# A change to a kernel

A Trainium2 kernel in raw Bass. Each change is traced through the code before it is run; then its result is given, and at the end why.

## The inputs

From the reference program:

~~~python
D_MODEL = 2048
BATCH = 1
SEQ = 128
DEPTH = 1
DEC_BATCH = 1
DEC_SEQ = 256
PAST_LEN = 128
GRID_W = 64
HEAD_DIM = 128
Q_BLOCK = 128
EPS = 1e-6
ROPE_THETA = 10000.0
DA_HEADS = 4
DA_DH = HEAD_DIM // 2
LRU_WIDTH = 512
LRU_BLOCKS = 4
LRU_BS = LRU_WIDTH // LRU_BLOCKS
LRU_C = 8.0
CONV_W = 4
CONV_LEFT = 2
NA_HEADS = 4
NA_ROWS = 8
NA_COLS = 16
GQA_Q_HEADS = 4
GQA_KV_HEADS = 2
IN_SPLITS = (DA_HEADS * HEAD_DIM, DA_HEADS * HEAD_DIM, DA_HEADS * HEAD_DIM,
             LRU_WIDTH, LRU_WIDTH,
             NA_HEADS * HEAD_DIM, NA_HEADS * HEAD_DIM, NA_HEADS * HEAD_DIM,
             GQA_Q_HEADS * HEAD_DIM, GQA_KV_HEADS * HEAD_DIM, GQA_KV_HEADS * HEAD_DIM)
IN_WIDTH = sum(IN_SPLITS)
MIX_WIDTH = DA_HEADS * HEAD_DIM + LRU_WIDTH + NA_HEADS * HEAD_DIM + GQA_Q_HEADS * HEAD_DIM
FFN_HIDDEN = ((8 * D_MODEL // 3 + 255) // 256) * 256
kernel_name = "hybrid_diffusion_parallel_heads_step"
~~~

The reference program's inputs, by name, type and shape:

~~~text
x_prompt: float32 [1, 128, 2048]
x_sample: float32 [1, 256, 2048]
cache_diff_kv: float32 [1, 1, 2, 128, 4, 128]
state_rglru: float32 [1, 1, 2, 512]
cache_na_kv: float32 [1, 1, 2, 128, 4, 128]
cache_gqa_kv: float32 [1, 1, 2, 128, 2, 128]
c: float32 [1, 2048]
c_ctx: float32 [2048]
w_mod: float32 [1, 2048, 12288]
b_mod: float32 [1, 12288]
norm_g: float32 [1, 4, 2048]
w_in: float32 [1, 2048, 5120]
diff_lambda_w: float32 [1, 4, 64]
lru_conv_w: float32 [1, 4, 512]
lru_conv_b: float32 [1, 512]
lru_gate_w: float32 [1, 2, 2, 4, 128, 128]
lru_gate_b: float32 [1, 2, 2, 512]
lru_lambda: float32 [1, 2, 512]
na_rpb: float32 [1, 4, 15, 31]
gqa_qk_g: float32 [1, 2, 128]
w_out: float32 [1, 2048, 2048]
w_ffn_in: float32 [1, 2048, 11264]
w_ffn_out: float32 [1, 5632, 2048]
~~~

## The kernel

This version passes the check below. Parts that the changes do not touch are left out, as marked.

~~~python
from contextlib import ExitStack
import numpy as np
import concourse.bass as bass
from concourse import mybir
F32 = mybir.dt.float32
F32R = mybir.dt.float32r
ALU = mybir.AluOpType
ACT = mybir.ActivationFunctionType
AX_X = mybir.AxisListType.X
P = 128
D = 2048
CTX, LAT = 128, 256
TB = (CTX + LAT) // P
T = CTX + LAT
KD = D // P
NC = 512
KG = 4
HD = 128
IN_W = 5120
IN_N = IN_W // NC
FFN = 5632
FFN_N = FFN // NC
FK = FFN // P
MOD_N = 6 * D // NC
# ... lines 25 to 29 left out
RAW = 6
RING = 2
HK = KG // 2
KH = KD // 2
KG2 = FK // KG
EARLY = 4
IN_STEPS = IN_N * KG
OUT_N = D // NC
# ... lines 38 to 47 stand in the diff
    return (s % EARLY, s // EARLY) if s < EARLY * KG else (s // KG, s % KG)
def step_key(s):
    if s < IN_STEPS:
        return ("in",) + in_step(s)
    if s < STEPS:
        return ("out", s % OUT_N, OUT_KG[(s - IN_STEPS) // OUT_N])
    return ("up", 0, 0)
def mod_tiles(s):
    if s < 2:
        return 0, []
    if s < EARLY:
        return FINE + s - 2, [0, 1, 2, 3]
    m, first = 4 + s // 2, s % 2 * 2
    return (m, [first, first + 1]) if m < len(MOD_K0) else (0, [])
def tile_plan():
# ... lines 63 to 69 stand in the diff
            plan.append(("gate", f - GATE_F, 0))
    plan += [("down", n, q) for n in range(D // NC) for q in range(KG2)]
    return plan
PLAN = tile_plan()
N_TILES = len(PLAN)
TILE = {key: t for t, key in enumerate(PLAN)}
GEMM_NO, MOD_NO = {}, {}
# ... lines 77 to 83 stand in the diff
    early = {("fine", m, j) for m in (2, 3) for j in range(2)} | {("mod", m, kg) for m in (4, 5) for kg in range(KG)}
    freed = {t: t for t in range(N_TILES)}
    freed[TILE[step_key(0)]] = TILE["fine", 3, 1] + 0.5
    held, slot, use, prior = {}, [], [], []
    for t, key in enumerate(PLAN):
        open_to = range(RAW + EXTRA) if key in early else range(RAW)
        s = min(open_to, key=lambda j: (freed[held[j][-1]] if j in held else -1, -j if key in early else j))
        prior.append(held[s][-1] if s in held else None)
        held.setdefault(s, []).append(t)
        slot.append(s)
        use.append(len(held[s]))
    return slot, use, prior
SLOT, USE, PRIOR = tile_slots()
SH_M, SC_M, G_M, SH_F, SC_F, G_F = (KD * j for j in range(6))
HEADS = [("D", h) for h in range(4)] + [("A", h) for h in range(4)] + [("C", h) for h in range(4)]
# ... lines 99 to 102 left out
def attention_gaps():
# ... lines 104 to 108 left out
    for hd, (kind, h) in enumerate(HEADS):
# ... lines 110 to 113 left out
        for tb in range(TB):
# ... lines 115 to 118 left out
        if hd + 1 < len(HEADS):
            if HEADS[hd + 1] not in (("D", 1), ("D", 3)):
# ... lines 121 to 125 left out
    for h in range(4):
        conv[TB * IN_STEPS + h] = ("D", h)
        conv[TB * IN_STEPS + 18 + h] = ("A", h)
    return {g: [task[1:] for task in sorted(tasks)] for g, tasks in gaps.items()}, conv
# ... lines 130 to 136 left out
CONV_NO = {_key: _i for _i, (_g, _key) in enumerate(sorted(CONV.items()))}
A_SCALE = {TB * IN_STEPS + 14 + _h: _h for _h in range(4)}
K_SLOT = [0, 0, 1, 1] + [hd % 2 for hd in range(4, 12)]
# ... lines 140 to 145 left out
def build(nc, wst, xt_d, x_p, x_s, cdiff, cna, cgqa, c, c_ctx, lam_w, gate_w, na_rpb, qk_g, par_d, tables_d,
          y_p, y_s, o_diff, o_state, o_na, o_gqa):
    silu_d = nc.dram_tensor("silu_rows", (2 * KD, P), F32, kind="Internal").ap()
    rpb_pad = nc.dram_tensor("rpb_pad", (GRID_W, 4 * NA_RHO * PADW), F32, kind="Internal").ap()
    base = (nc.sbuf_base + 31) // 32 * 32
    X0 = 0
    RW0 = X0 + TB * D * 4
    HI0 = RW0 + RAW * KG * NC * 4
    H0 = HI0 + RING * KG * NC * 4
    U0 = H0 + 2 * KD * T * 4
    P0 = U0 + FK * T * 4
    def at(name, shape, off, dt=F32):
        return nc.alloc_sbuf_tensor_at(name, shape, dt, offset=base + off)
    x_sb = at("x_sb", [P, TB, D], X0)
    xT = at("xT", [P, KD, T], X0)
    slot = lambda name, s: at(name, [P, XW], X0 + s * XW * 4)
    XP, XC, BGT, GT, GG = (slot(n, s) for s, n in enumerate(("lru_xp", "lru_xc", "lru_bg", "lru_gt", "lru_gg")))
# ... lines 163 to 166 left out
    gbc = at("gbc", [P, 2, HD], X0 + 20480)
    lamw = at("lamw", [P, 4, 64], X0 + 21504)
    tables = at("tables", [P, 448], X0 + 22784)
    junk = [at(f"junk{s}", [P, P], X0 + 23040 + 512 * s) for s in range(3)]
    kT = [at(f"kT{s}", [P, 512], X0 + s * 2048) for s in range(2)]
    qT = [at(f"qT{s}", [P, T], X0 + 4096 + s * 1536) for s in range(2)]
# ... lines 173 to 179 stand in the diff
    raw_at = [at(f"raw{s}", [P, KG, NC], RW0 + s * KG * NC * 4) for s in range(RAW)]
    raw_at += [at(f"raw_x{s}", [P, KG, NC], off) for s, off in enumerate((U0 + 26112, U0 + 34304, U0 + 59392))]
    whi = at("whi", [P, 2 * RING, HK * NC], HI0, F32R)
    wlo = at("wlo", [P, 2 * RAW, HK * NC], RW0, F32R)
    h_hi = at("h_hi", [P, KD, T], H0, F32R)
# ... lines 185 to 187 left out
    y2 = at("y2", [P, TB, D], H0 + KD * T * 4)
    ppad = at("ppad", [GRID_W, 4 * NA_RHO, PADW], U0 + 43008)
    rbs = at("rbs", [P, T], U0 + 24576)
    sq = at("sq", [P, KD, T], U0)
    xnT = at("xnT", [P, KD, T], U0 + 12288)
    ysq = at("ysq", [P, 4 * TB, NC], U0 + 12288)
    dump = at("dump", [P, 2 * TB, D // 2], H0)
    ysd = at("ysd", [P, TB, NC], U0)
    gate_sb = at("gate_sb", [P, 2, NC], U0 + 8192)
    diag_b = at("diag_b", [P, KG, P], U0 + 43008)
    dg3 = at("dg3", [P, TB, P], U0 + 12288)
    dsel = at("dsel", [P, TB, P], U0 + 13824)
    rows1 = at("rows1", [2 * KD, P], U0 + 57344)
    silu = at("silu", [P, 2, 2, KD], U0 + 58368)
    U = at("U", [P, IN_N, TB, NC], U0)
    pool_t = at("pool_t", [P, 768], U0 + 61440)
    gw = [at(f"gw{s}", [P, 4, P], off) for s, off in enumerate((U0 + 64512, U0 + 43008))]
    y1 = [at(f"y1_{n}", [P, TB, NC], off) for n, off in enumerate((U0, U0 + 61440, U0 + 6144, U0 + 36864))]
    y1p = y1[0:3] + [at("y1p_3", [P, TB, NC], X0 + 16384)]
    h3T = at("h3T", [P, FK, T], U0)
# ... lines 208 to 213 stand in the diff
    modc = at("modc", [P, 96, 2], P0 + 2048)
    stat = at("stat", [P, 2 * KD + 30], P0 + 2816)
    modrow = at("modrow", [P, NC], P0 + 3072)
    diag = at("diag", [P, KG, P], P0 + 3072)
    smalls = at("smalls", [P, 184], P0 + 5120)
# ... lines 219 to 233 left out
    with ExitStack() as ctx:
        ps = [ctx.enter_context(nc.psum_tensor(f"ps{b}", [P, NC], F32)) for b in range(8)]
        sem = lambda name: ctx.enter_context(nc.semaphore(name))
        raw_in = [sem(f"raw_in{s}") for s in range(RAW + EXTRA)]
        w_hi, w_lo, w_used, m_used = sem("w_hi"), sem("w_lo"), sem("w_used"), sem("m_used")
        par_in, rows_in, tab_in = sem("par_in"), sem("rows_in"), sem("tab_in")
        x_in = [sem(f"x_in{q}") for q in range(4)]
        xp_zero = sem("xp_zero")
        sp_a, sp_e = sem("sp_a"), sem("sp_e")
        rb_ok, xr_ok = sem("rb_ok"), sem("xr_ok")
        silu_t, stat_ok = sem("silu_t"), sem("stat_ok")
        sq_done, rs_done, xn_done = sem("sq_done"), sem("rs_done"), sem("xn_done")
        sq_sum, ms_ps, ms_ok, dg3_ok, rb_ps = sem("sq_sum"), sem("ms_ps"), sem("ms_ok"), sem("dg3_ok"), sem("rb_ps")
        xt_ps, xs_ok = sem("xt_ps"), sem("xs_ok")
        h_f, h_hs, h_ls = sem("h_f"), sem("h_hs"), sem("h_ls")
        stat_z, mod_row, mod_tr = sem("stat_z"), sem("mod_row"), sem("mod_tr")
        mod_col, acc_ps, part_a, part_d, u_done, y_done = (sem(n) for n in ("mod_col", "acc_ps", "part_a", "part_d", "u_done", "y_done"))
        l_setup, gw_in = sem("l_setup"), [sem(f"gw_in{s}") for s in range(2)]
        l_tr, l_xp, l_xc = sem("l_tr"), sem("l_xp"), sem("l_xc")
        l_gate, l_tanh, l_q, l_a, l_tq = sem("l_gate"), sem("l_tanh"), sem("l_q"), sem("l_a"), sem("l_tq")
        l_s, l_mu = sem("l_s"), sem("l_mu")
        l_g1, l_g2, l_gg, l_y = sem("l_g1"), sem("l_g2"), sem("l_gg"), sem("l_y")
        dch, pch = sem("dch"), sem("pch")
        rpb_w, bias_in, bias_ok, nd_sq = sem("rpb_w"), sem("bias_in"), sem("bias_ok"), sem("nd_sq")
        kvd_in, kva_in, kvc_in = sem("kvd_in"), sem("kva_in"), sem("kvc_in")
        lam_p, lam_e, lam_ok = sem("lam_p"), sem("lam_e"), sem("lam_ok")
        rope_ok, mb_hi, mb_lo = sem("rope_ok"), sem("mb_hi"), sem("mb_lo")
        st_t, st_cp = sem("st_t"), sem("st_cp")
        sc_ps, mx, ex, pr = sem("sc_ps"), sem("mx"), sem("ex"), sem("pr")
        t_ps, t_cp, pv_ps, o_ev = sem("t_ps"), sem("t_cp"), sem("pv_ps"), sem("o_ev")
        rc_ok, ss_ok, ra_ok, oa_sc = sem("rc_ok"), sem("ss_ok"), sem("ra_ok"), sem("oa_sc")
        cv_ps, cv_hi, cv_lo = sem("cv_ps"), sem("cv_hi"), sem("cv_lo")
        dg_ok, g_ps, y_part, y_add, y_cp, y_g = (sem(n) for n in ("dg_ok", "g_ps", "y_part", "y_add", "y_cp", "y_g"))
        y_sq, o_ps, x1_ok, x1_in = sem("y_sq"), sem("o_ps"), sem("x1_ok"), sem("x1_in")
        out_st, gate_ok = sem("out_st"), sem("gate_ok")
        s_tanh, s_silu, h3_ok = sem("s_tanh"), sem("s_silu"), sem("h3_ok")
# ... lines 270 to 275 stand in the diff
            return U[:, col // NC, tb, col % NC:col % NC + w]
        def u3(col, w):
            return U[:, col // NC, :, col % NC:col % NC + w]
        def width(tb):
            return P if tb == 0 else 3 * P
        def keys(tb):
            return slice(0, P) if tb == 0 else slice(P, 4 * P)
        def vblocks(kind, h, tb):
            col = {"A": AV + h * HD, "C": CV + h * HD, "D": DV + h // 2 * HD}[kind]
            if tb == 0:
                return [u1(0, col, HD)]
            hk = h if kind != "D" else h // 2
            cache = {"A": kvA, "C": kvC, "D": kvD}[kind][:, 1, hk * HD:(hk + 1) * HD]
# ... lines 289 to 291 left out
        KBASE = {"A": 0, "C": 8, "D": 12}
        QCOL = {"A": AQ, "C": CQ, "D": DQ}
# ... lines 294 to 302 left out
        def raw_of(t):
            return raw_at[SLOT[t]]
        def used(*key):
            return 2 * GEMM_NO[TILE[key]] + 2
# ... lines 307 to 314 left out
        for st in range(STEPS):
            if st < EARLY * KG or st >= IN_STEPS or st % KG == KG - 1:
# ... lines 317 to 320 left out
        def _(sp):
            sp.dma_start(par[:, :, :], par_d).then_inc(par_in, 16)
            for q in range(4):
                sp.dma_start(xT[:, KG * q:KG * q + KG, :], xt_d[:, KG * q:KG * q + KG, :]).then_inc(x_in[q], 16)
            for t in range(N_TILES):
                last = PRIOR[t]
                if last is not None:
                    if last in GEMM_NO:
# ... lines 329 to 334 stand in the diff
                    i = GATES_AT[PLAN[t]]
                    if i == 1:
                        sp.wait_ge(rpb_w, 80)
                    if i >= 2:
                        sp.wait_ge(l_gate, 4 * i - 4)
                    sp.dma_start(gw[i % 2][:, :, :], gate_w.rearrange("a d g n c e -> (a n) c (d g) e")[i]).then_inc(gw_in[i % 2], 16)
                sp.dma_start(raw_of(t).rearrange("p k n -> p (k n)"), wst[t]).then_inc(raw_in[SLOT[t]], 16)
            for tb in range(TB):
                for b in range(2):
                    part = slice(D // 2 * b, D // 2 * (b + 1))
                    sp.wait_ge(fin, 2 * tb + b + 1)
                    sp.dma_start(y_p[0, :, part] if tb == 0 else y_s[0, (tb - 1) * P:tb * P, part], x_sb[:, tb, part]).then_inc(out_st, 16)
            sp.wait_ge(out_st, 2 * TB * 16)
        @block.scalar
        def _(act):
            def hi(*key, bs=(0, 1)):
                t = TILE[key]
                g = GEMM_NO[t]
                act.wait_ge(raw_in[SLOT[t]], 16 * USE[t])
                for b in bs:
                    if g >= RING:
                        act.wait_ge(w_used, 2 * (g - RING) + b + 1)
                    nc.scalar.activation(whi[:, 2 * (g % RING) + b], raw_of(t)[:, HK * b:HK * b + HK].rearrange("p k n -> p (k n)"),
# ... lines 358 to 364 left out
            def acc_ready(s, tb):
                if tb < TB - 1:
                    act.wait_ge(acc_ps, 2 * ENDS[s] + tb + 1)
                else:
                    act.wait_ge(w_used, used(*step_key(s)))
            def part_out(n):
                for tb in range(TB):
                    if tb < TB - 1:
                        act.wait_ge(acc_ps, 2 * n + tb + 1)
                    else:
                        act.wait_ge(w_used, used(*step_key(n // 2 * 2 + 1)) - 1 + n % 2)
# ... lines 376 to 383 left out
            nc.scalar.activation(silu[:, 0].rearrange("p j k -> p (j k)"), pc1[:, 0:32], ACT.Tanh,
# ... lines 385 to 396 left out
            def h_shift(k):
# ... lines 398 to 400 left out
                nc.scalar.activation(h_hi[:, k, 0:CTX], xT[:, k, 0:CTX], ACT.Identity, bias=modc[:, SH_M + k, 1:2])
                nc.scalar.activation(h_hi[:, k, CTX:T], xT[:, k, CTX:T], ACT.Identity,
                                     bias=modc[:, SH_M + k, 0:1]).then_inc(h_hs, 1)
# ... lines 404 to 423 left out
            def lru_gates(i):
                for g in range(4):
                    d, kind = g % 2, g // 2
                    act.wait_ge(l_gate, i * 4 + g + 1)
# ... lines 428 to 439 left out
            def norm_squares(heads, col, sl0, done):
                for a in range(TB * heads):
                    if done + a >= 6:
                        act.wait_ge(nd_sq, done + a - 5)
                    nc.scalar.activation(pool_t[:, P * ((done + a) % 6):P * ((done + a) % 6) + P], u1(a // heads, col + a % heads * HD, HD),
                                         ACT.Square, accum_out=nds[:, sl0 + a:sl0 + a + 1]).then_inc(nd_sq, 1)
            def t_out(task):
                kind, what = task
                act.wait_ge(t_ps, T_NO[task] + 1)
                if kind == "P":
# ... lines 450 to 452 left out
                    dst, w = pT[:, 0:w], w
                elif kind == "K":
# ... lines 455 to 458 left out
                    dst, w = kT[K_SLOT[what]][:, :], 4 * P
                else:
                    if what > 1:
                        act.wait_ge(sc_ps, TB * (what - 1))
                    dst, w = qT[what % 2][:, :], T
                nc.scalar.activation(dst, ps[6][:, 0:w], ACT.Copy).then_inc(t_cp, 1)
            def exponent(u):
# ... lines 466 to 471 left out
                for j in range(nsoft(kind)):
                    ins = nc.scalar.activation(probs(u, j)[:, 0:w],
# ... lines 474 to 476 left out
                                               accum_out=psm[:, 2 * (u % 4) + j:2 * (u % 4) + j + 1])
                ins.then_inc(ex, 1)
            def group_out(s, tb):
                if s < IN_STEPS:
                    if s % KG == KG - 1:
# ... lines 482 to 487 stand in the diff
                elif s < IN_STEPS + OUT_N:
                    n = s - IN_STEPS
                    if tb == 0:
                        act.wait_ge(mb_lo, 4)
                        act.wait_ge(rope_ok, 2)
# ... lines 493 to 496 left out
                elif s >= STEPS - OUT_N:
                    n = s % OUT_N
                    act.wait_ge(y_add, TB * (s - IN_STEPS - OUT_N) + tb + 1)
# ... lines 500 to 502 left out
                    nc.scalar.activation(ysq[:, TB * n + tb, :], y1[n][:, tb, :], ACT.Square,
                                         scale=D ** -0.5, accum_out=yss[:, 4 * tb + n:4 * tb + n + 1]).then_inc(y_sq, 1)
            def gap(s, tb):
# ... lines 506 to 514 left out
                for what, u in GAPS[g]:
                    if what == "V" and UNITS[u][0] == "A":
# ... lines 517 to 520 left out
                        nc.scalar.activation(junk[a % 3][:, :], q_of(u), ACT.Square, accum_out=ssA[:, a:a + 1]).then_inc(ss_ok, 1)
                if g == TB * IN_STEPS - 1:
# ... lines 523 to 530 left out
            for s in range(STEPS):
                i, phase = (s - EARLY * KG) // 3, (s - EARLY * KG) % 3
                lru = 0 <= i < 4
                m, kgs = mod_tiles(s)
                if s > EARLY * KG:
                    gap(s - 1, 2)
                if s == 0:
                    rows_out(2)
                    rows_out(3)
                    hi(*step_key(1), bs=(0,))
                    h_shift(2)
                    h_shift(3)
                    hi(*step_key(1), bs=(1,))
# ... lines 544 to 546 left out
                if KG - 1 in kgs:
# ... lines 548 to 553 left out
                if s:
                    hi(*step_key(s + 1))
# ... lines 556 to 574 left out
                if s in (IN_STEPS - 2, IN_STEPS - 1):
                    act.wait_ge(w_used, used("in", IN_N - 1, 1))
# ... lines 577 to 582 left out
            def y_out(y, n, last):
                act.wait_ge(w_used, last)
                for tb in range(TB):
                    b = ps[3 * (n % 2) + tb]
                    nc.scalar.activation(y[:, tb, n * NC:(n + 1) * NC], b[:, :], ACT.Copy).then_inc(y_cp, 1)
                    ins = nc.scalar.activation(b[:, :], b[:, :], ACT.Square, scale=D ** -0.5,
                                               accum_out=yss[:, 4 * tb + n:4 * tb + n + 1])
                ins.then_inc(y_done, 1)
            gap(STEPS - 1, 2)
            for tb in range(TB):
                if tb == TB - 1:
                    hi("up", 0, 1, bs=(0,))
                for b in range(2):
                    act.wait_ge(x1_ok, 2 * tb + b + 1)
                    nc.scalar.activation(dump[:, 2 * tb + b, :], x_sb[:, tb, D // 2 * b:D // 2 * (b + 1)], ACT.Square,
                                         scale=D ** -0.5, accum_out=xsh[:, 2 * tb + b:2 * tb + b + 1]).then_inc(sq_done, 1)
# ... lines 599 to 626 left out
            for tb in range(TB):
                act.wait_ge(o_ps, tb + 1)
                nc.scalar.activation(ysd[:, tb, :], ps[3 + tb][:, :], ACT.Square, scale=D ** -0.5,
                                     accum_out=yss[:, 4 * tb + 3:4 * tb + 4]).then_inc(y_sq, 1)
        @block.tensor
        def _(pe):
            def halves(t):
                g = GEMM_NO[t]
                for b in range(2):
                    pe.wait_ge(w_lo, 2 * g + b + 1)
                    yield b, whi[:, 2 * (g % RING) + b], wlo[:, 2 * SLOT[t] + b]
            def fine_tile(m, j):
                t = TILE[("fine", m, j)]
                w = raw_of(t).rearrange("p k n -> p (k n)")
                if j == 0 and m >= 2:
                    pe.wait_ge(mod_col, m - 1)
                pe.wait_ge(raw_in[SLOT[t]], 16 * USE[t])
# ... lines 644 to 649 left out
            def mod_tile(m, kg):
                t = TILE[("mod", m, kg)]
                if kg == 0:
                    pe.wait_ge(mod_col, m if m >= 10 else m - 1)
                pe.wait_ge(raw_in[SLOT[t]], 16 * USE[t])
                for kk in range(KG):
                    k = KG * kg + kk
                    ins = nc.tensor.matmul(ps[mod_bank(m)][32 * kk:32 * kk + 32, :], stat[:, 2 * k:2 * k + 32], raw_of(t)[:, kk, :],
                                           start=(kg == 0), stop=(kg == KG - 1), tile_position=(0, 32 * kk),
# ... lines 659 to 665 left out
            def rows_tile(key, kg, bank, xh, xl, k_last):
                for b, wh, wl in halves(TILE[key]):
                    for kk in range(HK):
                        k = KG * kg + HK * b + kk
                        cols = slice(kk * NC, (kk + 1) * NC)
                        for tb in range(TB):
                            xs = slice(tb * P, (tb + 1) * P)
# ... lines 673 to 678 left out
            def last_tile(key, kg, bank, xh, xl, k_last):
                parts = list(halves(TILE[key]))
                for tb in range(TB):
                    xs = slice(tb * P, (tb + 1) * P)
                    acc = ps[bank + tb][:, :]
                    for b, wh, wl in parts:
                        for kk in range(HK):
                            k = KG * kg + HK * b + kk
                            cols = slice(kk * NC, (kk + 1) * NC)
# ... lines 688 to 691 left out
            def bank_freed(s, tb):
# ... lines 693 to 700 left out
                elif s == EARLY * KG:
                    pe.wait_ge(part_d, TB * (s - 2 - EARLY) + tb + 1)
                elif s <= IN_STEPS:
                    if s % KG == 0:
                        pe.wait_ge(u_done, TB * (s // KG - EARLY - 1) + tb + 1)
                elif s <= IN_STEPS + OUT_N:
                    pe.wait_ge(y_part, TB * (s - IN_STEPS - 1) + tb + 1)
                else:
                    pe.wait_ge(y_add, TB * (s - IN_STEPS - OUT_N - 1) + tb + 1)
            def rows_ready(s, k):
                if s < IN_STEPS:
                    pe.wait_ge(h_ls, k + 1)
                elif s < IN_STEPS + OUT_N:
# ... lines 714 to 716 left out
            def early_tile(s):
                pair, part = s // 2, s % 2
                for b, wh, wl in halves(TILE[step_key(s)]):
                    n = 2 * pair + b
                    for tb in range(TB):
                        xs = slice(tb * P, (tb + 1) * P)
# ... lines 723 to 727 left out
                        for kk in range(HK):
                            k = 2 * part + kk
                            cols = slice(kk * NC, (kk + 1) * NC)
# ... lines 731 to 737 left out
                        elif part:
# ... lines 739 to 742 left out
                        elif s == 0 and (b, tb) == (0, 2):
                            mod_turn(2)
                        elif s == 0 and (b, tb) == (1, 0):
                            fine_tile(3, 0)
                            fine_tile(3, 1)
                        elif s == 0 and (b, tb) == (1, 1):
                            mod_turn(3)
                        elif s >= 2 and (b, tb) == (0, 0):
                            mod_turn(FINE + s - 2)
            def step_tile(s, mid, gap):
                kg = step_key(s)[2]
# ... lines 754 to 756 left out
                parts = list(halves(TILE[step_key(s)]))
                alone = s < EARLY * KG or s >= IN_STEPS
                first, last = alone or kg == 0, alone or kg == KG - 1
                for tb in range(TB):
                    bank_freed(s, tb)
                    xs = slice(tb * P, (tb + 1) * P)
                    acc = ps[in_bank(s, tb)][:, :]
                    for b, wh, wl in parts:
                        for kk in range(HK):
                            k = KG * kg + HK * b + kk
                            cols = slice(kk * NC, (kk + 1) * NC)
                            if tb == 0:
                                rows_ready(s, k)
                            begin, end = first and b == 0 and kk == 0, last and b == 1 and kk == HK - 1
# ... lines 771 to 775 left out
                        elif tb == 0 and b == 0 and mid is not None and s < EARLY * KG:
                            mod_turn(mid)
                    if last and tb < TB - 1:
# ... lines 779 to 819 left out
            def lru_gates(i):
# ... lines 821 to 823 left out
                for g in range(4):
                    d, kind = g % 2, g // 2
                    nc.tensor.matmul(ps[4 + g][:, 0:LW], gw[i % 2][:, 2 * d + kind, :], XC[:, 0:LW], start=True, stop=True)\
                        .then_inc(l_gate, 1)
# ... lines 828 to 832 left out
            def keys_turn(hd):
# ... lines 834 to 836 left out
                if h == 0:
                    if kind == "D":
                        pe.wait_ge(rope_ok, 1)
                        pe.wait_ge(kvd_in, 16)
# ... lines 841 to 844 left out
                    else:
                        pe.wait_ge(kvc_in, 16)
                        pe.wait_ge(u_done, TB * (IN_N - EARLY))
# ... lines 848 to 918 left out
            def gap(g):
# ... lines 920 to 930 left out
                if g == TB * IN_STEPS - 1:
                    pe.wait_ge(l_y, 4)
                    pe.wait_ge(mod_col, len(MOD_K0))
# ... lines 934 to 938 left out
            for s in range(STEPS):
                m, kgs = mod_tiles(s)
                for kg in kgs:
                    mod_tile(m, kg)
                if s == EARLY * KG:
                    lru_turn(0)
                step_tile(s, m if KG - 1 in kgs else None, gap)
# ... lines 946 to 951 left out
            for tb, busy in enumerate((26, 10, 5)):
                for _ in range(busy):
                    nc.tensor.matmul(ps[3][:, NC - P:NC], ones[:, :], ident[:, :], start=True, stop=True, skip_group_check=True)
# ... lines 955 to 961 left out
            def up(k, bank, w, xs, first, last):
                return nc.tensor.matmul(ps[bank][:, 0:T], w[:, k % KH * P:(k % KH + 1) * P], xs[:, k, :], start=first, stop=last)
# ... lines 964 to 967 left out
            first = [halves(TILE[("up", 0, part)]) for part in range(2)]
# ... lines 969 to 980 left out
            for f in range(1, FK):
                for part in range(2):
                    if f >= 4 and part == 0:
                        pe.wait_ge(h3_ok, f - 3)
                    for b, wh, wl in halves(TILE[("up", f, part)]):
# ... lines 986 to 1003 left out
        def _(dve):
            count = [0]
            def link(ins):
                count[0] += 1
                ins.then_inc(dch, 1)
                dve.wait_ge(dch, count[0])
            V = nc.vector
            def lo(*key, bs=(0, 1)):
                t = TILE[key]
                g = GEMM_NO[t]
                for b in bs:
                    dve.wait_ge(w_hi, 2 * g + b + 1)
                    V.tensor_tensor(wlo[:, 2 * SLOT[t] + b], raw_of(t)[:, HK * b:HK * b + HK].rearrange("p k n -> p (k n)"),
# ... lines 1017 to 1019 left out
            link(V.scalar_tensor_tensor(silu[:, 1].rearrange("p j k -> p (j k)"), silu[:, 0].rearrange("p j k -> p (j k)"),
                                        1.0, pc1[:, 0:32], ALU.add, ALU.mult))
# ... lines 1022 to 1033 left out
            link(V.tensor_tensor(dsel[:, :, :], ps[0][:, 0:T].rearrange("p (t n) -> p t n", n=P),
                                 ident[:, :].unsqueeze(1).to_broadcast([P, TB, P]), ALU.mult))
            V.tensor_reduce(xss[:, :], dsel[:, :, :], AX_X, ALU.add).then_inc(ms_ok, 1)
# ... lines 1037 to 1054 left out
            def row_scaled(k, n):
                return V.tensor_tensor(xT[:, k:k + n, :], xT[:, k:k + n, :], rbs[:, :].unsqueeze(1).to_broadcast([P, n, T]), ALU.mult)
            def mod_out(m):
                k0, w = MOD_K0[m], MOD_W[m]
                dve.wait_ge(mod_tr, m + 1)
                link(V.tensor_reduce(modc[:, k0:k0 + w, :],
                                     ps[mod_bank(m)][:, 0:w * P].rearrange("p (f j c) -> p f c j", f=w, j=KG)[:, :, 0:2, :],
                                     AX_X, ALU.add))
                V.tensor_tensor(modc[:, k0:k0 + w, :], modc[:, k0:k0 + w, :],
                                pc1[:, 32 + k0:32 + k0 + w].unsqueeze(2).to_broadcast([P, w, 2]), ALU.add).then_inc(mod_col, 1)
            def gain(k0, j, one, ks=range(KD)):
                a, n = ks[0], len(ks)
                g = pc2[:, NG + KD * j + a:NG + KD * j + a + n].unsqueeze(2).to_broadcast([P, n, 2])
                m = modc[:, k0 + a:k0 + a + n, :]
# ... lines 1069 to 1072 left out
            def modulate(k):
                dve.wait_ge(xt_ps, k + 1)
                src = ps[xt_bank(k)]
                V.tensor_scalar(xnT[:, k, 0:CTX], src[:, 0:CTX], modc[:, SC_F + k, 1:2], modc[:, SH_F + k, 1:2],
                                ALU.mult, ALU.add)
                V.tensor_scalar(xnT[:, k, CTX:T], src[:, CTX:T], modc[:, SC_F + k, 0:1], modc[:, SH_F + k, 0:1],
# ... lines 1079 to 1090 left out
            def col_scaled(k, n, m):
                dve.wait_ge(mod_col, m + 1)
                gain(SC_M, 0, True, range(k, k + n))
                V.tensor_tensor(xT[:, k:k + n, 0:CTX], xT[:, k:k + n, 0:CTX],
                                modc[:, SC_M + k:SC_M + k + n, 1:2].to_broadcast([P, n, CTX]), ALU.mult)
                return V.tensor_tensor(xT[:, k:k + n, CTX:T], xT[:, k:k + n, CTX:T],
                                       modc[:, SC_M + k:SC_M + k + n, 0:1].to_broadcast([P, n, LAT]), ALU.mult)
            def first_h(k):
# ... lines 1099 to 1102 left out
                V.scalar_tensor_tensor(h_lo[:, k, 0:CTX], xT[:, k, 0:CTX], modc[:, SH_M + k, 1:2],
                                       h_hi[:, k, 0:CTX].bitcast(F32), ALU.add, ALU.subtract)
                V.scalar_tensor_tensor(h_lo[:, k, CTX:T], xT[:, k, CTX:T], modc[:, SH_M + k, 0:1],
# ... lines 1106 to 1123 left out
            lo(*step_key(1), bs=(0,))
            first_h(2)
            first_h(3)
            lo(*step_key(1), bs=(1,))
            row_scaled(2 * KG, KG).then_inc(xr_ok, 1)
            row_scaled(3 * KG, KG).then_inc(xr_ok, 1)
            def part_add(s):
                n, kg = in_step(s)
                for tb in range(TB):
                    if tb < TB - 1:
                        dve.wait_ge(acc_ps, 2 * ENDS[s] + tb + 1)
                    else:
                        dve.wait_ge(w_used, used("in", n, kg))
                    if kg == 1:
# ... lines 1138 to 1151 left out
            def lru_decay(i):
                for d in range(2):
                    dve.wait_ge(l_tanh, i * 4 + d + 1)
                    sp = sp4[:, 4 * d + i:4 * d + i + 1]
                    V.tensor_scalar(RT[d][:, 0:LW], RT[d][:, 0:LW], sp, sp, ALU.mult, ALU.add).then_inc(l_q, 1)
# ... lines 1157 to 1165 left out
            def lru_scan(i):
# ... lines 1167 to 1169 left out
                cx, lt = slice(0, CTX), slice(L0, L0 + LAT)
# ... lines 1171 to 1173 left out
                cr, lr = slice(CTX - 1, None, -1), slice(L0 + LAT - 1, L0 - 1, -1)
# ... lines 1175 to 1184 left out
            def row_max(u):
# ... lines 1186 to 1189 left out
                for j in range(nsoft(kind)):
# ... lines 1191 to 1200 left out
                    link(V.tensor_reduce(mxt[:, col:col + 1], src, AX_X, ALU.max))
# ... lines 1202 to 1222 left out
            def group_add(s, tb):
                if s < IN_STEPS + OUT_N:
                    return
                n, j = s % OUT_N, (s - IN_STEPS) // OUT_N
                if tb < TB - 1:
                    dve.wait_ge(acc_ps, 2 * ENDS[s] + tb + 1)
                else:
                    dve.wait_ge(w_used, used(*step_key(s)))
                if j == 1:
                    dve.wait_ge(y_part, TB * n + tb + 1)
                else:
                    dve.wait_ge(y_add, TB * (s - IN_STEPS - 2 * OUT_N) + tb + 1)
                src = y1p if j < 3 else y1
                dst = y1p if j < 2 else y1
                if (j, n, tb) == (2, 3, 0):
                    dve.wait_ge(stored, 7 * 16)
                V.tensor_tensor(dst[n][:, tb, :], src[n][:, tb, :], ps[tb][:, :], ALU.add).then_inc(y_add, 1)
# ... lines 1240 to 1262 left out
            def diagonal(g0, n, cond, idx):
                if idx >= 8:
                    dve.wait_ge(g_ps, idx)
                elif idx >= 2:
                    dve.wait_ge(g_ps, idx - 1)
                dst = diag_b if idx < 8 and idx % 2 else diag
                for f in range(4):
                    ins = V.tensor_scalar(dst[:, f, :], ident[:, :], modc[:, g0 + 4 * n + f, cond:cond + 1], None, ALU.mult)
                ins.then_inc(dg_ok, 1)
            def y_gate(y, n, idx):
                dve.wait_ge(g_ps, idx + 2)
                for tb in range(TB):
                    dve.wait_ge(y_cp, 3 * n + tb + 1)
                    V.tensor_tensor(y[:, tb, n * NC:(n + 1) * NC], y[:, tb, n * NC:(n + 1) * NC],
                                    ps[7 if tb == 0 else 6][:, :], ALU.mult).then_inc(y_g, 1)
            def y1_gate(n, tb):
# ... lines 1279 to 1284 stand in the diff
                m, kgs = mod_tiles(s)
                n = s - (STEPS - OUT_N)
                if s > EARLY * KG:
                    gap(s - 1, 2)
                if n >= 0:
                    diagonal(G_M, n, 0, 2 * n + 1)
# ... lines 1291 to 1293 left out
                        dve.wait_ge(xr_ok, 1)
                        col_scaled(KG, KG, m).then_inc(xs_ok, 1)
                    else:
                        for k in range(KG, 2 * KG):
                            first_h(k)
                if lru and phase == 0:
# ... lines 1300 to 1305 stand in the diff
                if KG - 1 in kgs and EARLY <= s < EARLY * KG:
                    mod_out(m)
                    if m < 10 and m % 2 == 0:
                        dve.wait_ge(xr_ok, m // 2 - 1)
                        col_scaled(KG * (m // 2 - 1), KG, m).then_inc(xs_ok, 1)
                if s == 2:
                    softplus()
                if s in (7, 11):
                    for k in range(s + 1, s + 1 + KG):
                        first_h(k)
                if EARLY <= s < EARLY * KG:
                    part_add(s)
                if s >= EARLY * KG:
# ... lines 1319 to 1324 stand in the diff
                    lru_scan(i)
                if s in (IN_STEPS - 2, IN_STEPS - 1):
                    for b in range(2 * (s % 2), 2 * (s % 2) + 2):
                        dve.wait_ge(mb_hi, b + 1)
                        V.tensor_tensor(h_lo[:, 4 + b, :].rearrange("p (t f) -> p t f", f=P), u3(BX + b * P, P),
                                        h_hi[:, 4 + b, :].rearrange("p (t f) -> p t f", f=P).bitcast(F32),
                                        ALU.subtract).then_inc(mb_lo, 1)
                if s == IN_STEPS + 7:
                    dve.wait_ge(mod_col, len(MOD_K0))
                    gain(G_M, 1, False)
# ... lines 1335 to 1340 stand in the diff
            def residual(tb):
                y1_gate(3, tb)
                dve.wait_ge(y_g, 9 + tb + 1)
                dve.wait_ge(rs_done, 2 + tb)
                for n in range(4):
                    x = x_sb[:, tb, n * NC:n * NC + NC]
# ... lines 1347 to 1368 left out
            def gate_dots(j):
                t = TILE[("gate", j, 0)]
                w = raw_of(t).rearrange("p k n -> p (k n)")
# ... lines 1372 to 1375 left out
                dve.wait_ge(raw_in[SLOT[t]], 16 * USE[t])
                for c, dst in ((0, product[:, :]), (1, w)):
                    V.scalar_tensor_tensor(dst, w, 1.0, sbc[:, c, :], ALU.mult, ALU.mult,
                                           accum_out=modc[:, G_F + j, c:c + 1]).then_inc(dot_ok, 1)
            for f in range(FK):
# ... lines 1381 to 1394 left out
                if f == GATE_F + KD:
                    dve.wait_ge(dot_ok, 2 * KD)
                    link(V.tensor_tensor(modc[:, G_F:G_F + KD, :], modc[:, G_F:G_F + KD, :],
                                         pc1[:, 32 + G_F:32 + G_F + KD].unsqueeze(2).to_broadcast([P, KD, 2]), ALU.add))
# ... lines 1399 to 1411 left out
            for tb in range(TB):
                dve.wait_ge(y_sq, 12 + tb + 1)
                V.tensor_tensor(y2[:, tb, 3 * NC:], ps[3 + tb][:, :], gate_sb[:, 0 if tb == 0 else 1, :], ALU.mult).then_inc(y_g, 1)
                dve.wait_ge(y_g, 21 + tb + 1)
                dve.wait_ge(rs_done, 8 + tb)
                for b in range(2):
                    c = slice(D // 2 * b, D // 2 * (b + 1))
# ... lines 1419 to 1421 left out
        def _(pool):
            G = nc.gpsimd
            count = [0]
            def link(ins):
                count[0] += 1
                ins.then_inc(pch, 1)
                pool.wait_ge(pch, count[0])
# ... lines 1429 to 1436 left out
            inv_rms(xrs[:, :], xss[:, :], 3, D).then_inc(rs_done, 1)
            pool.wait_ge(srow_ok, 1)
            pool.dma_start(silu_d, srow[:, :]).then_inc(srow_w, 16)
            pool.wait_ge(h_ls, 2 * KG)
            for h in range(4):
                src = bass.AP(tensor=na_rpb.tensor, offset=(h * 15 + 4) * 31, ap=[[0, GRID_W], [31, NA_RHO], [1, 31]])
# ... lines 1443 to 1445 left out
            pool.wait_ge(h_ls, KD)
            G.memset(XP[:, :], 0.0).then_inc(xp_zero, 1)
            pool.dma_start(tables[:, :], tables_d).then_inc(tab_in, 16)
            pool.dma_start(gbc[:, :, :].rearrange("p j d -> p (j d)"),
                           bass.AP(tensor=qk_g.tensor, offset=0, ap=[[0, P], [1, 2 * HD]])).then_inc(tab_in, 16)
# ... lines 1451 to 1457 stand in the diff
                    n //= 2
                    link(G.tensor_tensor(v[:, :, 0:n], v[:, :, 0:n], v[:, :, n:2 * n], ALU.add))
            pool.wait_ge(tab_in, 48)
            lw = lamw[:, :, :].rearrange("p (a b) d -> p a b d", b=2)
            lp = pool_t[:, 0:128].rearrange("p (a d) -> p a d", d=64)
# ... lines 1463 to 1465 left out
            def norm_d(heads, col, gi, sl0, done):
# ... lines 1467 to 1469 left out
                for tb in range(TB):
                    v = u1(tb, col, heads * HD).rearrange("p (h d) -> p h d", d=HD)
                    st = s[:, tb * heads:(tb + 1) * heads]
                    link(G.tensor_tensor(v, v, st.unsqueeze(2).to_broadcast([P, heads, HD]), ALU.mult))
                    link(G.tensor_tensor(v, v, gbc[:, gi, :].unsqueeze(1).to_broadcast([P, heads, HD]), ALU.mult))
            def rope(col, groups, half, cos0, sin0):
                w = 2 * half
                for tb in (1, 2):
                    for g0 in range(0, groups, 256 // w):
# ... lines 1479 to 1482 left out
                        tab = lambda c0: tables[:, c0 + (tb - 1) * w:c0 + tb * w].rearrange("p (a f) -> p a f", f=half)\
                            .unsqueeze(1).to_broadcast([P, ng, 2, half])
# ... lines 1485 to 1493 left out
            def store(dst, src):
                pool.dma_start(dst, src).then_inc(stored, 16)
                stores[0] += 16
            for n in range(4):
# ... lines 1498 to 1503 left out
                G.tensor_tensor(GG[:, 0:T], GG[:, 0:T], BGT[:, 0:T], ALU.mult).then_inc(l_gg, 1)
                if n == 0:
                    norm_d(2, DK, 1, 12, 6)
                    pool.wait_ge(lam_e, 1)
                    link(G.tensor_tensor(lamt[:, 0:1], lamt[:, 3:4], lamt[:, 2:3], ALU.subtract))
# ... lines 1509 to 1514 stand in the diff
                    pool.sem_inc(rope_ok, 1)
# ... lines 1516 to 1521 stand in the diff
            rope(AK, 8, 16, 64, 128)
            pool.sem_inc(rope_ok, 1)
            pool.wait_ge(u_done, TB * 3)
            store(o_diff[0, 0, 0].rearrange("s h d -> s (h d)"), u1(0, AK, 512))
            store(o_diff[0, 0, 1].rearrange("s h d -> s (h d)"), u1(0, AV, 512))
# ... lines 1527 to 1531 left out
            for h in range(4):
                for r in range(4):
                    src = bass.AP(tensor=rpb_pad.tensor, offset=(h * NA_RHO + NA_OFF - r) * PADW + GRID_W - 1,
# ... lines 1535 to 1538 left out
            G.tensor_tensor(nb, nb, tables[:, 0:64].unsqueeze(1).to_broadcast([P, 32, GRID_W]), ALU.add).then_inc(bias_ok, 1)
            pool.wait_ge(u_done, TB * (IN_N - EARLY))
# ... lines 1541 to 1573 left out
            pool.wait_ge(srow_w, 16)
            pool.wait_ge(h_ls, 2 * KD)
            pool.dma_start(sbc[:, :, :].rearrange("p j k -> p (j k)"),
                           bass.AP(tensor=silu_d.tensor, offset=0, ap=[[0, P], [1, 2 * D]])).then_inc(sbc_in, 16)
# ... lines 1578 to 1586 left out
_OUTS = [(1, CTX, D), (1, LAT, D), (1, 1, 2, CTX, 4, HD), (1, 1, 2, 512), (1, 1, 2, CTX, 4, HD), (1, 1, 2, CTX, 2, HD)]
def weight_tiles(w_mod, w_in, w_out, w_ffn_in, w_ffn_out):
    def rows(w, n, kg):
        block = w[KG * P * kg:KG * P * (kg + 1), NC * n:NC * (n + 1)]
        return block.reshape(KG, P, NC).transpose(1, 0, 2).reshape(P, KG * NC)
    def chunk(w, n):
        return w[:, P * n:P * (n + 1)].reshape(KD, P, P).transpose(1, 0, 2).reshape(P, KD * P)
    def pair(w, a):
        k = slice(2 * P * (a % 2), 2 * P * (a % 2 + 1))
        blocks = [IN_BLOCKS[a // 2 * 2 + b] for b in range(2)]
        return np.concatenate([w[k, NC * n:NC * (n + 1)].reshape(2, P, NC).transpose(1, 0, 2).reshape(P, 2 * NC) for n in blocks], 1)
    out = np.empty((N_TILES, P, KG * NC), w_mod.dtype)
    for t, (kind, a, b) in enumerate(PLAN):
        if kind == "mod":
# ... lines 1601 to 1606 stand in the diff
            out[t] = pair(w_in, a)
        elif kind == "in":
            out[t] = rows(w_in, IN_BLOCKS[a], b)
        elif kind == "out":
            out[t] = rows(w_out, a, b)
        elif kind == "up":
# ... lines 1613 to 1631 left out
def columns(inp):
    out = np.zeros((P, 3, P), np.float32)
    for j, names in enumerate(_COLUMNS):
# ... lines 1635 to 1638 left out
def kernel(**inputs):
# ... lines 1640 to 1642 left out
    inp = {k: np.asarray(v) for k, v in inputs.items()}
    arrays = {"weights": weight_tiles(*(inp[n][0] for n in ("w_mod", "w_in", "w_out", "w_ffn_in", "w_ffn_out")))}
# ... lines 1645 to 1650 left out
    aps = [nc.dram_tensor("in_" + n, a.shape, F32, kind="ExternalInput").ap() for n, a in arrays.items()]
    outs = [nc.dram_tensor(f"out_{i}", shape, F32, kind="ExternalOutput").ap() for i, shape in enumerate(_OUTS)]
    build(nc, *aps, *outs)
    r = run_bass_kernel_spmd(nc, [{"in_" + n: a for n, a in arrays.items()}], core_ids=[0])
    return tuple(r.results[0][f"out_{i}"] for i in range(len(_OUTS)))
~~~

## The check

Each version is built for the chip and then run in the instruction-level simulator with its race detector on. The run must end, and the outputs must be finite and agree with the reference within bounds. A version can fail by a data race, a semaphore race, a deadlock, NaN or inf, wrong values, a read of memory that it has not written, or a refusal by the build. The simulator fills memory that was never written with NaN and refuses most reads of bytes that still belong to an earlier tile.

## Change 1, to the kernel above

~~~diff
--- before.py
+++ after.py
@@ -38,10 +38,14 @@
 OUT_KG = [1, 3, 0, 2]
 STEPS = IN_STEPS + OUT_N * KG
 FINE = 4
-MOD_K0 = [16, 0, 18, 2] + [4 * j for j in [5, 1, 6, 2, 7, 3] + list(range(8, 20))]
+MOD_K0 = [16, 0, 18, 2] + [4 * j for j in [5, 1, 6, 2, 7, 3] + list(range(10, 20))]
 MOD_W = [2] * FINE + [4] * (len(MOD_K0) - FINE)
 MOD_ENDS = [sum(MOD_W[:m + 1]) for m in range(len(MOD_W))]
 GATE_F = 4
+DOTS = 8
+DOT_SLOTS = {c + 3 * 30 - 1: c for c in range(2 * DOTS)}
+def dot_tiles(s):
+    return [DOT_SLOTS[x] // 2 for x in range(3 * s, 3 * s + 3) if x in DOT_SLOTS and DOT_SLOTS[x] % 2 == 0]
 def mod_keys(m):
     return [("fine", m, j) for j in range(2)] if m < FINE else [("mod", m, kg) for kg in range(KG)]
 def in_step(s):
@@ -63,7 +67,7 @@
     plan = mod_keys(0) + mod_keys(1) + [step_key(0)] + mod_keys(2) + mod_keys(3) + [step_key(1)]
     for s in range(2, STEPS):
         m, kgs = mod_tiles(s)
-        plan += [("mod", m, kg) for kg in kgs] + [step_key(s)]
+        plan += [("mod", m, kg) for kg in kgs] + [step_key(s)] + [("dot", j, 0) for j in dot_tiles(s)]
     for f in range(FK):
         plan += [("up", f, part) for part in range(2)]
         if GATE_F <= f < GATE_F + KD:
@@ -77,7 +81,7 @@
 for _t, _key in enumerate(PLAN):
     if _key[0] in ("mod", "fine"):
         MOD_NO[_t] = len(MOD_NO)
-    elif _key[0] != "gate":
+    elif _key[0] not in ("gate", "dot"):
         GEMM_NO[_t] = len(GEMM_NO)
 EXTRA = 3
 def tile_slots():
@@ -173,7 +177,7 @@
     pT = at("pT", [P, T], X0 + 7168)
     pb = [at(f"pb{s}", [P, T], X0 + 8704 + s * 1536) for s in range(2)]
     kvA = at("kvA", [P, 2, 512], X0 + 11776)
-    kvD = at("kvD", [P, 2, 256], U0 + 55296)
+    kvD = at("kvD", [P, 2, 256], U0 + 64512)
     nabias = at("nabias", [P, 4, 2, 4, GRID_W], U0 + 12288)
     kvC = at("kvC", [P, 2, 512], U0 + 20480)
     rows_st = at("rows_st", [8, P], X0 + 15872)
@@ -208,6 +212,10 @@
     srow = at("srow", [2 * KD, P], U0 + 58880)
     sbc = at("sbc", [P, 2, D], U0 + 51200)
     product = at("product", [P, D], U0 + 43008)
+    sbm = [[at(f"sbm{c}{b}", [P, D // 2], off) for b, off in enumerate(offs)]
+           for c, offs in enumerate(((U0 + 49152, U0 + 53248), (U0 + 57344, X0 + 16384)))]
+    dot_out = at("dot_out", [P, NC], X0 + 20480)
+    dot_sum = at("dot_sum", [P, DOTS, 2, 3], U0 + 66560)
     par = at("par", [P, 3, P], P0)
     pc1, pc2, ident = par[:, 0], par[:, 1], par[:, 2]
     ones = at("ones", [P, P], P0 + 1536)
@@ -270,6 +278,7 @@
         jh, jl = sem("jh"), sem("jl")
         fin = sem("fin")
         srow_t, srow_ok, srow_w, sbc_in, dot_ok = (sem(n) for n in ("srow_t", "srow_ok", "srow_w", "sbc_in", "dot_ok"))
+        sbm_in, gm_ok = sem("sbm_in"), sem("gm_ok")
         stored = sem("stored")
         block = ctx.enter_context(nc.Block())
         def u1(tb, col, w):
@@ -329,6 +338,8 @@
                         sp.wait_ge(w_used, 2 * GEMM_NO[last] + 2)
                     elif PLAN[last][0] == "gate":
                         sp.wait_ge(dot_ok, 2 * PLAN[last][1] + 2)
+                    elif PLAN[last][0] == "dot":
+                        sp.wait_ge(gm_ok, 6 * PLAN[last][1] + 6)
                     else:
                         sp.wait_ge(m_used, MOD_NO[last] + 1)
                 if PLAN[t] in GATES_AT:
@@ -482,6 +493,8 @@
                         n = s // KG
                         if n == EARLY and tb == 0:
                             act.wait_ge(rpb_w, 80)
+                        if n == IN_N - 2 and tb == 0:
+                            act.wait_ge(gm_ok, 6 * DOTS)
                         if n == IN_N - 1 and tb == 0:
                             act.wait_ge(pv_ps, A0)
                         u_out(n, [tb])
@@ -1279,6 +1292,34 @@
                 dve.wait_ge(g_ps, 2 * n + (1 if tb == 0 else 2))
                 dve.wait_ge(y_sq, TB * n + tb + 1)
                 V.tensor_tensor(y1[n][:, tb, :], y1[n][:, tb, :], ps[4 + 2 * (n % 2) + (tb > 0)][:, :], ALU.mult).then_inc(y_g, 1)
+            def gate_part(x):
+                if x not in DOT_SLOTS:
+                    return
+                j, second = DOT_SLOTS[x] // 2, DOT_SLOTS[x] % 2
+                t = TILE[("dot", j, 0)]
+                w = raw_of(t).rearrange("p k n -> p (k n)")
+                lo_, hi_ = slice(0, D // 2), slice(D // 2, D)
+                if second:
+                    dve.wait_ge(gm_ok, 6 * j + 4)
+                    for c, dst in ((0, w[:, lo_]), (1, w[:, hi_])):
+                        V.scalar_tensor_tensor(dst, w[:, hi_], 1.0, sbm[c][1][:, :], ALU.mult, ALU.mult,
+                                               accum_out=dot_sum[:, j, c, 2:3]).then_inc(gm_ok, 1)
+                    return
+                if j == 0:
+                    dve.wait_ge(sbm_in, 64)
+                dve.wait_ge(raw_in[SLOT[t]], 16 * USE[t])
+                for b in range(2):
+                    q = slice(NC * b, NC * b + NC)
+                    if b or j:
+                        dve.wait_ge(gm_ok, 6 * j + 2 * b)
+                    for c, dst in ((0, dot_out[:, :]), (1, w[:, q])):
+                        V.scalar_tensor_tensor(dst, w[:, q], 1.0, sbm[c][0][:, q], ALU.mult, ALU.mult,
+                                               accum_out=dot_sum[:, j, c, b:b + 1]).then_inc(gm_ok, 1)
+            def gate_columns():
+                dve.wait_ge(gm_ok, 6 * DOTS)
+                m = modc[:, G_M:G_M + DOTS, :]
+                link(V.tensor_reduce(m, dot_sum[:, :, :, :], AX_X, ALU.add))
+                link(V.tensor_tensor(m, m, pc1[:, 32 + G_M:32 + G_M + DOTS].unsqueeze(2).to_broadcast([P, DOTS, 2]), ALU.add))
             for s in range(STEPS):
                 i, phase = (s - EARLY * KG) // 3, (s - EARLY * KG) % 3
                 lru = 0 <= i < 4
@@ -1300,6 +1341,7 @@
                     lru_conv(i)
                 if s:
                     lo(*step_key(s + 1))
+                gate_part(3 * s)
                 if n > 0:
                     for tb in range(TB):
                         y1_gate(n - 1, tb)
@@ -1319,6 +1361,7 @@
                     gap(s, 0)
                     if KG - 1 in kgs:
                         mod_out(m)
+                gate_part(3 * s + 1)
                 if lru and phase == 1:
                     lru_decay(i)
                 if lru and phase == 2:
@@ -1335,6 +1378,9 @@
                     gain(SC_F, 2, True)
                 if s >= EARLY * KG:
                     gap(s, 1)
+                gate_part(3 * s + 2)
+                if s == IN_STEPS - KG:
+                    gate_columns()
                 if -1 <= n < OUT_N - 1:
                     diagonal(G_M, n + 1, 1, 2 * n + 2)
             dve.wait_ge(x1_in, 32)
@@ -1451,7 +1497,6 @@
             pool.dma_start(lamw[:, :, :].rearrange("p j d -> p (j d)"),
                            bass.AP(tensor=lam_w.tensor, offset=0, ap=[[0, P], [1, 256]])).then_inc(tab_in, 16)
             pool.wait_ge(rpb_w, 80)
-            pool.dma_start(kvD[:, :, :], cgqa.rearrange("b a j p h d -> p (b a j) (h d)")).then_inc(kvd_in, 16)
             def halves(v, left):
                 n = v.shape[-1]
                 while n > left:
@@ -1509,6 +1554,9 @@
                     G.tensor_scalar(neglam[:, :], lamt[:, 0:1], 1.0, -LAM_INIT, ALU.mult, ALU.add).then_inc(lam_ok, 1)
                 if n == 1:
                     norm_d(4, DQ, 0, 0, 18)
+                if n == 3:
+                    pool.wait_ge(l_gate, 12)
+                    pool.dma_start(kvD[:, :, :], cgqa.rearrange("b a j p h d -> p (b a j) (h d)")).then_inc(kvd_in, 16)
                 if n == 2:
                     rope(DQ, 4, 32, 192, 320)
                     rope(DK, 2, 32, 192, 320)
@@ -1516,6 +1564,11 @@
             store(o_gqa[0, 0, 0].rearrange("s h d -> s (h d)"), u1(0, DK, 256))
             store(o_gqa[0, 0, 1].rearrange("s h d -> s (h d)"), u1(0, DV, 256))
             pool.wait_ge(l_y, 4)
+            pool.wait_ge(srow_w, 16)
+            for c in range(2):
+                for b in range(2):
+                    pool.dma_start(sbm[c][b][:, :], bass.AP(tensor=silu_d.tensor, offset=D * c + D // 2 * b,
+                                                            ap=[[0, P], [1, D // 2]])).then_inc(sbm_in, 16)
             pool.dma_start(kvA[:, :, :], cdiff.rearrange("b a j p h d -> p (b a j) (h d)")).then_inc(kva_in, 16)
             pool.wait_ge(u_done, TB * 2)
             rope(AQ, 8, 16, 64, 128)
@@ -1601,6 +1654,8 @@
             out[t] = rows(w_mod, MOD_K0[a] // 4, b)
         elif kind == "fine":
             out[t] = chunk(w_mod, MOD_K0[a] + b)
+        elif kind == "dot":
+            out[t] = w_mod[:, P * (G_M + a):P * (G_M + a + 1)].T
         elif kind == "gate":
             out[t] = w_mod[:, P * (G_F + a):P * (G_F + a + 1)].T
         elif kind == "in" and b == 0 and a < EARLY:
~~~

### Trace

1. Diff in order.
- `MOD_K0` loses j = 8, 9; `DOTS`, `DOT_SLOTS` and `dot_tiles` appear.
- `PLAN` gets ("dot", j, 0) tiles after `step_key(s)`. They are excluded from `GEMM_NO`.
- `kvD` moves from U0+55296 to U0+64512.
- New buffers `sbm` (4 x 4096 B), `dot_out` and `dot_sum`; new semaphores `sbm_in`, `gm_ok`.
- SP releases a dot tile's slot on `gm_ok >= 6j+6`.
- ACT waits `gm_ok >= 48` before `u_out(8)`.
- DVE gains `gate_part` at three points of each step, and `gate_columns` at s = 36.
- Pool moves the `kvD` load behind `l_gate >= 12` and adds four `sbm` loads.
- `weight_tiles` packs transposed gate weights.

2. Column coverage. `MOD_K0` has 4 + 6 + 10 = 20 entries. The removed entries are k0 = 32 and 36, columns 32..39. `G_M` is 2*16 = 32, and the dots cover 32..39. `gate_columns` reduces the last axis of [P, 8, 2, 3] into modc[:, 32:40, :] and adds pc1[:, 64:72]. No column is missed or covered twice.

3. New space. `kvD` is 2*256*4 = 2048 B, so 64512..66560. `dot_sum` is 8*2*3*4 = 192 B, so 66560..66752. The U region is 44*384*4 = 67584 B. Both fit.

4. `kvD` now shares bytes with `gw[0]`, which serves i = 0 and 2. PE's matmuls for i = 2 bring `l_gate` to 12, and Pool waits `l_gate >= 12` before the DMA. No later i uses `gw[0]`. The reads of `gw[0]` finish before the load.

5. `sbm[0]` is at U0+49152..57344, inside U blocks 8 and 9 (49152..61440). `sbm[1][0]` is at 57344..61440. `srow` at 58880..59392 is read by Pool's own DMA, and `pool.wait_ge(srow_w, 16)` precedes the loads. ACT's `gm_ok >= 48` guards the later U block 8 write, and U block 9 follows it on ACT. `dot_out` at X0+20480..22528 covers `gbc` and `lamw`. The printed Pool reads of these stand before the `sbm` DMAs, and DVE waits `sbm_in >= 64`. That order holds.

6. Arithmetic inside a dot. The first part makes four increments, 6j to 6j+4: q = 0 and q = 1, each with c = 0 to `dot_out` and then c = 1 in place. The wait `gm_ok >= 6j + 2b` separates the two `dot_out` writes. The second part waits 6j+4, with c = 0 writing w[:, lo_] while w[:, hi_] stays intact for c = 1. It makes two increments, to 6j+6. The weights used in c = 1 are unmodified at that read. The release value in SP equals the final count.

7. Where the parts fall. `DOT_SLOTS` maps x = 89..104 to c = 0..15.
- x = 89 is s = 29, third call: first part of dot 0.
- x = 90 is s = 30, first call: second part of dot 0.
- x = 91 and 92 (s = 30): dot 1.
- x = 103 and 104 (s = 34): dot 7.
`dot_tiles` gives s = 29: [0]; 30: [1]; 31: [2, 3]; 32: [4]; 33: [5, 6]; 34: [7].

8. Plan order around dot 0. `mod_tiles(30)`: m = 4 + 15 = 19, first = 0, and 19 < 20, so [0, 1]. `mod_tiles(31)`: m = 19, [2, 3]. With dot 0 at index t: t+1 mod(19,0), t+2 mod(19,1), t+3 the in tile of step 30, t+4 dot 1, t+5 mod(19,2), t+6 mod(19,3), t+7 the in tile of step 31.

9. Which slot does t+6 take? `tile_slots` picks the slot among range(6) whose last tile has the least `freed`, and `freed[t] = t` except for the step 0 tile. The extra slots are open only to early keys, up to mod 5. By step 29 the six slots hold the six most recent tiles, so t+6 takes dot 0's slot: `PRIOR[mod(19,3)]` is dot 0. The step 31 tile follows at t+7, in the slot of mod(19,0).

10. Can that slot be released in time? SP runs its loop in order. At mod(19,3) it executes `sp.wait_ge(gm_ok, 6 * PLAN[last][1] + 6)`, which is `gm_ok >= 6`. Until it passes, the DMA of the step 31 tile is not issued. Counts 5 and 6 come only from `gate_part(90)`, since x = 89 reaches 4.

11. DVE at s = 30 executes `if s: lo(*step_key(s + 1))` and then `gate_part(3 * s)`. The `lo` is for step 31. It waits `w_hi >= 2*g + 1` for that tile's GEMM number. ACT raises this in `hi(*step_key(31))`, after `act.wait_ge(raw_in[SLOT[t]], 16 * USE[t])`. That `raw_in` count needs the step 31 DMA, queued on SP behind the wait of step 10.

12. The loop closes: SP waits for `gm_ok` 6 from DVE; DVE waits for `w_hi` of step 31 from ACT; ACT waits for `raw_in` of step 31 from SP. Could another engine raise one of them? `gm_ok` is incremented only in `gate_part`, and `w_hi` for that tile comes from ACT's single `hi` call. The waits are in-order instructions of their engines, so timing cannot avoid the cycle. The Trainium skill on hangs names an unsatisfiable set of waits as such a cause.

13. Remaining places. The `scalar_tensor_tensor` operands are all in SBUF on 128 partitions starting at 0, so they share a quadrant, as the VectorE page of the Trainium skill asks. `sbm_in` is awaited only at its full 64, four DMAs of 16, so a partial completion cannot satisfy it. `mod_bank` and much of the gap code are left out; the cycle does not rest on them.

14. Weighing. The memory overlaps inspected are ordered and the sums are complete. The certain fault is the three-engine cycle around step 30: dot 0's slot is needed by a tile ahead of step 31, while its second half is queued on DVE behind the split of step 31. The forecast is that the run stops there in a deadlock, before any output is written by the final steps. Unprinted lines could hide an earlier race, though nothing printed points to one.

Verdict before the run: it deadlocks (chance of passing: 4 in 100).

### Result

The version deadlocked.

~~~text
DeadlockException: Deadlock detected!
simulate(): machine quiescent with 9 timeline(s) still parked — deadlock:
  Core 0: SP waits for DVE, DVE waits for ACT, ACT waits for SP.
  Core 0: SP is stuck at I-354 (DMACopy, kernel.py:352): gm_ok (Sem222) is 4 and must be >= 6. DVE I-13396 (TensorScalarPtr, kernel.py:1305) would add 1, but comes 2 instructions after I-13392, where DVE is stuck; 43 more instructions would add to it.
  Core 0: DVE is stuck at I-13392 (TensorTensor, kernel.py:1029): w_hi (Sem109) is 62 and must be >= 63. ACT I-1193 (Activation, kernel.py:368) would add 1, but comes 1 instruction after I-1192, where ACT is stuck; 313 more instructions would add to it.
  Core 0: ACT is stuck at I-1192 (EventSemaphore, just before kernel.py:368): raw_in3 (Sem103) is 256 and must be >= 272. SP I-356 (DMACopy, kernel.py:352) would add 16, but comes 1 instruction after I-354, where SP is stuck; 29 more instructions would add to it.
  Core 0: PL is stuck at I-15544 (EventSemaphore, just before kernel.py:1584): pv_ps (Sem189) is 1 and must be >= 12. PE I-4664 (Matmult, kernel.py:900) would add 1, but comes 3 instructions after I-4661, where PE is stuck; 34 more instructions would add to it.
  Core 0: PE is stuck at I-4661 (EventSemaphore, just before kernel.py:900): t_cp (Sem188) is 3 and must be >= 4. ACT I-1198 (Activation, kernel.py:475) would add 1, bu
~~~

## Trying a fix

Steps 9 to 12 found this cycle: SP at `gm_ok` 4 of 6, DVE at `w_hi` 62 of 63, ACT at `raw_in3` 256 of 272. A repair must run dot 0's second part before `lo` of step 31; swapping the two calls does that.

~~~diff
--- before.py
+++ after.py
@@ -1340,7 +1340,7 @@
                 if lru and phase == 0:
                     lru_conv(i)
+                gate_part(3 * s)
                 if s:
                     lo(*step_key(s + 1))
-                gate_part(3 * s)
                 if n > 0:
                     for tb in range(TB):
~~~

At s = 30 DVE now brings `gm_ok` to 6 before it waits for step 31, so SP can proceed. The earlier first parts of dots 2 and 5 wait on slots last used by mod(19,1) and step 31, both usable by then. Dots 1 and 3 finish before the step 32 and 34 splits that need their slots. The left-out gap code and the moved buffers remain the risk, but the printed orders hold. Chance of passing: 82 in 100.

The patched version passed the check.

The run confirms that dot 0's second part ahead of step 31's split lets the program end with outputs in bounds; the patched version was not run on a chip. The patch cures the fault. At s = 30 to 34 the next split now stands behind a dot part. The word "must" in the forecast of the fix is too strong: dot 0 could also stand later in `PLAN`, after mod(19,1), so that its slot goes to a tile loaded after step 31's; that is untested. An offset of `3 * 30 - 2` in `DOT_SLOTS`, with both halves of dot 0 in step 29, looks possible too but is untested.

## Why change 1 failed

Each engine meets its waits in program order, so a release queued behind a wait that needs the released slot never comes. The rule follows from the code's order of waits. Before the change the weight tiles of these steps were released by PE through `w_used` and `m_used`; no slot of these steps waited for a DVE dot that stands behind the next split. A chip would hang too; it was not run there.

The trace in hindsight. The forecast was right, and by the true cause. Steps 8 to 12 decided it. Recounted, the 20 `MOD_K0` entries, x = 89 to 104 and the byte ranges hold.

The result agrees with step 12 that only `gate_part` raises `gm_ok`: the 4 increments made, the one named and the 43 more are the 48 of the eight dots. Step 5 rested on printed Pool reads only, with later Pool lines left out, and did not take up the `sbm` quarter at `X0 + 16384`; the patched version passed with both layouts unchanged. Step 14 left a possible earlier race open; the first run reported the deadlock instead, and the run of the patched version reported no race.

To carry over. When a new kind of tile joins a shared slot ring and its last read comes later than its place in the plan, find which tile inherits its slot. Check that the releasing instruction does not stand, on its own engine, behind a wait for the inheritor's own load or for any load queued after it.
